# A change to a kernel

A Trainium2 kernel in raw Bass. Each change is traced through the code before it is run; then its result is given, and at the end why.

## The inputs

From the reference program:

~~~python
D_MODEL = 1024
BATCH = 1
SEQ = 512
DEPTH = 2
MEM_LEN = 256
D_FF = ((8 * D_MODEL // 3 + 255) // 256) * 256
D_MIX = D_MODEL
W_A = 3 * D_MIX // 8
W_B = 3 * D_MIX // 8
W_C = D_MIX - W_A - W_B
RG_BLOCK = 64
RG_HEADS = W_A // RG_BLOCK
RG_CONV_K = 4
RG_C = 8.0
GLA_HEADS = 4
GLA_DV = W_B // GLA_HEADS
GLA_DK = GLA_DV // 2
GLA_RANK = 16
GLA_TAU = 16.0
GLA_CHUNK = 64
CONV_K = 31
CONV_GROUPS = 4
XA_HEADS = 4
XA_HEAD_DIM = D_MODEL // XA_HEADS
ALPHA = (2.0 * DEPTH) ** 0.25
BETA = (8.0 * DEPTH) ** -0.25
EPS = 1e-5
SPLIT_SIZES = (W_A, W_A, GLA_HEADS * GLA_DK, GLA_HEADS * GLA_DK, W_B, W_B, GLA_RANK, 2 * W_C)
N_IN_COLS = 2 * W_A + 2 * GLA_HEADS * GLA_DK + 2 * W_B + GLA_RANK + 2 * W_C
kernel_name = "hybrid_rglru_gla_conformer_deepnorm"
~~~

The reference program's inputs, by name, type and shape:

~~~text
x: float32 [1, 512, 1024]
mem: float32 [1, 256, 1024]
ffn1_w_in: float32 [2, 1024, 5632]
ffn1_w_out: float32 [2, 2816, 1024]
ln1_g: float32 [2, 1024]
ln1_b: float32 [2, 1024]
mix_w_in: float32 [2, 1024, 2448]
rg_conv_w: float32 [2, 4, 384]
rg_conv_b: float32 [2, 384]
rg_w_r: float32 [2, 6, 64, 64]
rg_b_r: float32 [2, 384]
rg_w_i: float32 [2, 6, 64, 64]
rg_b_i: float32 [2, 384]
rg_lambda: float32 [2, 384]
gla_w_gate: float32 [2, 16, 192]
gla_b_gate: float32 [2, 192]
gla_norm_g: float32 [2, 96]
cv_dw_w: float32 [2, 31, 256]
cv_dw_b: float32 [2, 256]
cv_gn_g: float32 [2, 256]
cv_gn_b: float32 [2, 256]
mix_w_out: float32 [2, 1024, 1024]
ln2_g: float32 [2, 1024]
ln2_b: float32 [2, 1024]
xa_w_q: float32 [2, 1024, 1024]
xa_w_kv: float32 [2, 1024, 2048]
xa_w_o: float32 [2, 1024, 1024]
ln3_g: float32 [2, 1024]
ln3_b: float32 [2, 1024]
ffn2_w_in: float32 [2, 1024, 5632]
ffn2_w_out: float32 [2, 2816, 1024]
ln4_g: float32 [2, 1024]
ln4_b: float32 [2, 1024]
~~~

## The kernel

This version passes the check below. Parts that the changes do not touch are left out, as marked.

~~~python
import concourse.bass as bass
from concourse import mybir
from contextlib import ExitStack
F32 = mybir.dt.float32
F32R = mybir.dt.float32r
U32 = mybir.dt.uint32
ALU = mybir.AluOpType
ACT = mybir.ActivationFunctionType
AX = mybir.AxisListType
LAYERS = 2
SEQ = 512
D = 1024
# ... lines 13 to 15 left out
KT = D // P
# ... lines 17 to 21 left out
AT, CT = W_A // P, W_C // P
RG_K, CONV_K = 4, 31
# ... lines 24 to 26 left out
DVT = 3
MIXK = AT + HEADS + CT
MIXT = AT + DVT + CT
# ... lines 30 to 33 left out
S_IN = (0, 119)
S_OUT = (44, 163)
S_MIX, S_K, S_MIXOUT, S_V, S_Q, S_AO = 60, 79, 87, 95, 103, 111
# ... lines 37 to 39 left out
def slot_width(s):
    if S_OUT[0] <= s < S_MIX or s >= S_OUT[1]:
        return FT // 2 * P
    if S_MIX + V_SLOT <= s < S_MIX + V_SLOT + 2:
# ... lines 44 to 63 left out
def x_count(layer, n, k, h=0):
# ... lines 65 to 74 left out
V_DB = V_DW + CONV_K * CT
# ... lines 76 to 94 left out
def pieces(s):
    if S_MIXOUT <= s < S_V:
        return 2 + HEADS
    if s - S_MIX == MIX_SLOT["k", 0]:
        return 3
    return HEADS if s - S_MIX in [MIX_SLOT["g", j] for j in range(DVT)] else 1
# ... lines 101 to 116 left out
def hybrid_decoder(nc, x_in, mem_in, consts_in, vecs_in, mats_in, w_in1, w_out1, w_in2, w_out2,
                   w_mix, w_v, w_mixout, w_kv, w_q, w_o, out):
    ctx = ExitStack()
    with ctx:
        def sb(name, shape, dt=F32):
            return ctx.enter_context(nc.sbuf_tensor(name, shape, dt))
        def sem(name):
            return ctx.enter_context(nc.semaphore(name))
        x = sb("x", [P, KT, SEQ])
        act_hi = sb("act_hi", [P, KT, SEQ], F32R)
        act_lo = sb("act_lo", [P, KT, SEQ], F32R)
# ... lines 128 to 138 left out
        norm_gain = sb("norm_gain", [P, DVT])
        lam = sb("lam", [P, 13 * AT])
        with ExitStack() as part:
            h_hi = part.enter_context(nc.sbuf_tensor("h_hi", [P, FT, SEQ], F32R))
            h_lo = part.enter_context(nc.sbuf_tensor("h_lo", [P, FT, SEQ], F32R))
# ... lines 144 to 160 left out
        psum = ctx.enter_context(nc.psum_tensor("psum", [P, 8, SEQ], F32))
# ... lines 162 to 166 left out
        def bank(b, rows=P, cols=SEQ):
# ... lines 168 to 185 left out
        XA_W, U_W = SEQ + RG_K - 1, SEQ + CONV_K - 1
# ... lines 187 to 194 left out
        CC = [tile(18 + t) for t in range(CT)]
        SQ = [u_pad[:, t, 0:SEQ] for t in range(CT)]
# ... lines 197 to 217 left out
        def mixed_tile(k):
            kind, i = MIXED[k]
            return {"r": XC, "c": CC, "h": OO}[kind][i]
# ... lines 221 to 230 left out
        gate_silu = sem("gate_silu")
        h_made = sem("h_made")
        h_split = sem("h_split")
        z_added = sem("z_added")
        z_squared = sem("z_squared")
        z_summed = sem("z_summed")
        stats_ready = sem("stats_ready")
        var_ready = sem("var_ready")
        root_ready = sem("root_ready")
        half_done = sem("half_done")
        mean_squared = sem("mean_squared")
        y_centered = sem("y_centered")
        evac = sem("evac")
        lam_log, lam_q, lam_tanh, lam_ready = (sem("lam_log"), sem("lam_q"), sem("lam_tanh"),
                                               sem("lam_ready"))
        xc_ready = sem("xc_ready")
        rg_gate_ready = sem("rg_gate_ready")
        rg_gate_read = sem("rg_gate_read")
        rg_factors = sem("rg_factors")
        rg_scanned = sem("rg_scanned")
        gla_gate_ready = sem("gla_gate_ready")
        gla_log = sem("gla_log")
        gla_cum = sem("gla_cum")
        gla_exp = sem("gla_exp")
        gla_qk = sem("gla_qk")
        ktok_ready, ktok_read = sem("ktok_ready"), sem("ktok_read")
        u_ready, state_ready = sem("u_ready"), sem("state_ready")
        score_ready, score_masked = sem("score_ready"), sem("score_masked")
        o_ready, o_read = sem("o_ready"), sem("o_read")
        rms_ready, rms_root = sem("rms_ready"), sem("rms_root")
        conv_done = sem("conv_done")
        gn_mean, gn_centered, gn_squared = sem("gn_mean"), sem("gn_centered"), sem("gn_squared")
# ... lines 263 to 268 stand in the diff
        kv_split = sem("kv_split")
        q_hi_made, q_split = sem("q_hi_made"), sem("q_split")
        qk_ready = sem("qk_ready")
        max_ready = sem("max_ready")
        exp_ready = sem("exp_ready")
        probs_ready = sem("probs_ready")
        pT_ready, pT_hi_made, pT_split = sem("pT_ready"), sem("pT_hi_made"), sem("pT_split")
        ctx_ready, ctx_hi_made, ctx_split = sem("ctx_ready"), sem("ctx_hi_made"), sem("ctx_split")
        x_finished = sem("x_finished")
        out_stored = sem("out_stored")
        pool_wait_carrier, dve_wait_carrier = sem("pool_wait_carrier"), sem("dve_wait_carrier")
        block = ctx.enter_context(nc.Block())
        @block.sync
        def _(sp):
            def begin(layer, s):
                n = layer * SLOTS + s
                if n >= RAW:
                    sp.wait_ge(slot_split, n - RAW + 1)
                return raw[:, n % RAW, 0:slot_width(s)], raw_loaded[n % RAW]
            def rows(dram, n):
                return dram[bass.ds(n, 1)].rearrange("a p n -> (a p) n")
            def by_tile(t):
                return t.rearrange("p (k c) -> p k c", c=P)
            def load(dram, layer, s, i, per_layer):
                to, loaded = begin(layer, s)
                sp.dma_start(to, rows(dram, layer * per_layer + i)).then_inc(loaded, 16)
            def stage(dram, layer, s0, n, per_layer=None, first=0):
                for i in range(n):
                    load(dram, layer, s0 + i, first + i, per_layer or n)
            def mix_tile(layer, kind, i):
                return rows(w_mix, layer * len(MIX_TILES) + MIX_AT[kind, i])
            def first_keys(layer, s):
# ... lines 301 to 313 left out
            def mixed_weights(layer, s, m):
# ... lines 315 to 317 left out
                for h in range(HEADS):
                    sp.dma_start(by_tile(to[h * 32:(h + 1) * 32, AT * P:(AT + DVT) * P]),
                                 src[0:DV, (AT + h) * P:(AT + h + 1) * P].rearrange(
                                     "(j i) c -> i j c", j=DVT)).then_inc(loaded, 16)
                sp.dma_start(to[:, (AT + DVT) * P:MIXT * P],
                             src[:, (AT + HEADS) * P:MIXK * P]).then_inc(loaded, 16)
            for layer in range(0, LAYERS):
                stage(w_in1, layer, S_IN[0], 44)
                stage(w_out1, layer, S_OUT[0], 16)
                for s in range(MIX_SLOTS):
                    if V_SLOT <= s < V_SLOT + 2:
                        load(w_v, layer, S_MIX + s, s - V_SLOT, 2)
# ... lines 330 to 334 left out
                    if (kind, i) == ("k", 0):
                        first_keys(layer, S_MIX + s)
                    elif kind == "g":
                        head_gates(layer, S_MIX + s, i)
                    else:
                        load(w_mix, layer, S_MIX + s, MIX_AT[kind, i], len(MIX_TILES))
                stage(w_kv, layer, S_K, 8, 16)
                for m in range(KT):
                    mixed_weights(layer, S_MIXOUT + m, m)
                stage(w_kv, layer, S_V, 8, 16, 8)
                stage(w_q, layer, S_Q, 8)
                stage(w_o, layer, S_AO, 8)
                stage(w_in2, layer, S_IN[1], 44)
# ... lines 348 to 355 left out
        def _(pool):
            def split(layer, s):
                n = layer * SLOTS + s
                pool.wait_ge(w_hi_made, n + 1)
                width = slot_width(s)
                nc.gpsimd.tensor_tensor(w_lo[:, n % SPLIT, 0:width], raw[:, n % RAW, 0:width],
                                        w_hi[:, n % SPLIT, 0:width].bitcast(F32),
                                        ALU.subtract).then_inc(slot_split, 1)
            def split_first_x():
                for k in range(KT):
                    pool.wait_ge(x_hi_made, k + 1)
                    nc.gpsimd.tensor_tensor(act_lo[:, k, :], x[:, k, :],
                                            act_hi[:, k, :].bitcast(F32),
                                            ALU.subtract).then_inc(x_split, 1)
            def split_x(layer, n, h, k):
                cols = HALVES[h]
                pool.wait_ge(x_hi_made, x_count(layer, n, k + 1, h))
                nc.gpsimd.tensor_tensor(act_lo[:, k:k + 2, cols], x[:, k:k + 2, cols],
                                        act_hi[:, k:k + 2, cols].bitcast(F32),
                                        ALU.subtract).then_inc(x_split, 2)
            def after_norm(layer, s, x_layer, n):
                split(layer, s)
                split_x(x_layer, n, 0, 0)
                split(layer, s + 1)
                for h in range(2):
                    for k in range(0 if h else 2, KT, 2):
                        split_x(x_layer, n, h, k)
            def slots(layer, s0, s1):
                for s in range(s0, s1):
                    split(layer, s)
            for layer in range(0, LAYERS):
                if layer == 0:
                    slots(layer, 0, 2)
                    split_first_x()
                else:
# ... lines 391 to 403 stand in the diff
        def _(pe):
            def passes(o, a_hi, a_lo, b_hi, b_lo, start, stop):
                nc.tensor.matmul(o, a_hi, b_hi, start=start, stop=False)
                nc.tensor.matmul(o, a_hi, b_lo, start=False, stop=False)
                return nc.tensor.matmul(o, a_lo, b_hi, start=False, stop=stop)
            def weight(r, u):
                return w_hi[:, r, u * P:(u + 1) * P], w_lo[:, r, u * P:(u + 1) * P]
            def act(k):
                return act_hi[:, k, :], act_lo[:, k, :]
            def hi_ready(layer, s):
                pe.wait_ge(w_hi_made, layer * SLOTS + s + 1)
            def slot_ready(layer, s):
                pe.wait_ge(slot_split, layer * SLOTS + s + 1)
            def tile_of(layer, s, o, operand, n, start=True, stop=True, hi_arrived=None,
                        lo_arrived=None):
                r = ring(layer, s)
                hi_ready(layer, s)
                for k in range(n):
                    hi = weight(r, k)[0]
                    b_hi, b_lo = operand(k)
                    if hi_arrived:
                        hi_arrived(k)
                    nc.tensor.matmul(o, hi, b_hi, start=start and k == 0, stop=False)
                    if lo_arrived:
                        lo_arrived(k)
                    nc.tensor.matmul(o, hi, b_lo, start=False, stop=False)
                slot_ready(layer, s)
                for k in range(n):
                    last = nc.tensor.matmul(o, weight(r, k)[1], operand(k)[0],
                                            start=False, stop=stop and k == n - 1)
                last.then_inc(slot_multiplied, 1)
            def tokens_of(layer, s, n, outs, a_hi, a_lo, width, k0, summed=None):
# ... lines 436 to 452 left out
            def first_pair(layer, s, n, hi_arrived, lo_arrived, act=act):
                slot_ready(layer, s)
                slot_ready(layer, s + 1)
                for k in range(n):
# ... lines 457 to 462 left out
                    lo_arrived(k)
# ... lines 464 to 474 left out
            def first_pair_by_halves(layer, s, x_layer, n):
                def hi_by_hi(g, k, cols, start=False):
                    nc.tensor.matmul(psum[:, g, cols], weight(ring(layer, s + g), k)[0],
                                     act_hi[:, k, cols],
                                     start=start, stop=False)
                def lo_by_hi(g, k, cols):
                    nc.tensor.matmul(psum[:, g, cols], weight(ring(layer, s + g), k)[1],
                                     act_hi[:, k, cols],
                                     start=False, stop=False)
                def hi_by_lo(g, k, cols, stop=False):
                    return nc.tensor.matmul(psum[:, g, cols], weight(ring(layer, s + g), k)[0],
                                            act_lo[:, k, cols],
# ... lines 487 to 567 left out
            def ffn(layer, f, n):
                base = layer * (2 * FT) + f * FT
                def pair(i):
                    s = S_IN[f] + 2 * i
# ... lines 572 to 576 left out
                if f == 0 and layer == 0:
                    first_pair(layer, S_IN[f], KT, *first_x())
                elif f == 0:
                    first_pair_by_halves(layer, S_IN[f], layer - 1, 3)
                else:
                    first_pair_by_halves(layer, S_IN[f], layer, 2)
# ... lines 583 to 633 left out
            def mixer(layer):
                E = layer * EVACS
                def project(kind, i):
# ... lines 637 to 641 left out
                    tile_of(layer, S_MIX + MIX_SLOT[kind, i], bank(MIX_BANK[kind, i]), act, KT)
# ... lines 643 to 658 left out
                def values():
                    pe.wait_ge(rg_gate_read, layer * 6 + 6)
                    pe.wait_ge(gla_exp, layer * 2 + 2)
                    for s in range(2):
                        tokens_of(layer, S_MIX + V_SLOT + s, 4,
                                  [bank(4 + t, P, W_B) for t in range(TT)],
                                  act_hi, act_lo, W_B, s * 4)
# ... lines 666 to 704 left out
                def output(j):
# ... lines 706 to 724 left out
                    last.then_inc(o_ready, 1)
                def mean_squares():
                    pe.wait_ge(block32_set, 1)
                    for j in range(DVT):
                        pe.wait_ge(o_read, layer * DVT + j + 1)
                        last = nc.tensor.matmul(bank(4), block32[:, :], OSQ[j], start=j == 0,
                                                stop=j == DVT - 1)
                    last.then_inc(rms_ready, 1)
                def group_norm(t, source, ready, signal):
                    pe.wait_ge(ready, layer * CT + t + 1)
                    nc.tensor.matmul(bank(CONV_BANK[t]), block64, source[t],
                                     start=True, stop=True).then_inc(signal, 1)
                def memory_key(m):
                    if m == 0:
                        pe.wait_ge(mem_split, layer + 1)
                    if m < 2:
                        pe.wait_ge(evac, E + EV["ya", m + 1])
                    else:
                        pe.wait_ge(kv_read, layer * 12 + m - 1)
                    tile_of(layer, S_K + m, bank((m + 1) % 2, P, MEM),
                            lambda k: (mem_hi[:, k, :], mem_lo[:, k, :]), KT)
                first_pair_by_halves(layer, S_MIX, layer, 0)
                project("xa", 2)
                project("cg", 0)
                pe.wait_ge(vectors_loaded, (layer + 1) * VECTOR_LOADS * 16)
                project("ca", 0)
                recurrent_gates(0)
                recurrent_gates(1)
                project("k", 0)
                recurrent_gates(2)
                project("k", 1)
                linear_gates()
                project("q", 0)
                project("q", 1)
                project("cg", 1)
                project("ca", 1)
                values()
                project("g", 0)
                turned_keys()
                scores(0)
                project("g", 1)
                scores(1)
                update(0)
                update(1)
# ... lines 769 to 796 stand in the diff
                    tokens_of(layer, S_V + 4 * half + s, 2,
# ... lines 798 to 807 stand in the diff
                def q_tile(m):
                    if m >= 2:
                        pe.wait_ge(q_split, layer * KT + m - 1)
                    if m == 0:
                        pe.wait_ge(kv_read, layer * 12 + 11)
                        tile_of(layer, S_Q, bank(0), act, KT, True, True, *x_arrived(layer, 1))
                        return
                    if m == 1:
                        pe.wait_ge(kv_read, layer * 12 + 12)
                    tile_of(layer, S_Q + m, bank(m % 2), act, KT)
                def scores(h):
                    pe.wait_ge(kv_split, layer * 2 + 2)
                    pe.wait_ge(q_split, layer * KT + 2 * h + 2)
                    if h >= 1:
                        pe.wait_ge(exp_ready, layer * XH + h)
                    for t in range(TT):
                        o = psum[:, 2 + t // 2, t % 2 * MEM:(t % 2 + 1) * MEM]
                        cols = slice(t * P, (t + 1) * P)
                        for u in range(2):
                            k = 2 * h + u
                            last = passes(o, q_hi[:, k, cols], q_lo[:, k, cols],
                                          kT_hi[:, k, :], kT_lo[:, k, :], u == 0, u == 1)
                    last.then_inc(qk_ready, 1)
                def turn(h):
                    pe.wait_ge(probs_ready, layer * XH + h + 1)
                    if h >= 1:
                        pe.wait_ge(pT_split, layer * XH + h)
                    for t in range(TT):
                        for m in range(2):
                            last = nc.tensor.transpose(psum[:, 4 + m, t * P:(t + 1) * P],
                                                       probs[:, h % 2, t, m * P:(m + 1) * P], ident)
                    last.then_inc(pT_ready, 1)
# ... lines 840 to 903 left out
        def _(act):
# ... lines 905 to 921 left out
            def step(layer, s):
                w_hi_of(layer * SLOTS + s + SPLIT)
            w_hi_of(0)
            w_hi_of(1)
            for k in range(KT):
                act.wait_ge(x_loaded[k // 2], 16)
                A(act_hi[:, k, :], x[:, k, :], ACT.Copy).then_inc(x_hi_made, 1)
# ... lines 929 to 948 left out
            def scaled(layer, n, k):
                affine(layer, n, k, slice(0, SEQ))
                act.drain()
                A(act_hi[:, k, :], x[:, k, :], ACT.Copy).then_inc(x_hi_made, 1)
            def scaled_pair(layer, n, h, k):
# ... lines 954 to 960 left out
                A(act_hi[:, k:k + 2, cols], x[:, k:k + 2, cols], ACT.Copy).then_inc(x_hi_made, 2)
# ... lines 962 to 976 left out
            def ffn(layer, f, n):
                base = layer * (2 * FT) + f * FT
                s0 = layer * SLOTS + S_IN[f]
# ... lines 980 to 1011 left out
            def mixer(layer):
                def read(kind, i):
                    step(layer, S_MIX + MIX_SLOT[kind, i])
# ... lines 1015 to 1025 left out
                def square_o(j):
                    act.wait_ge(o_ready, layer * DVT + j + 1)
                    A(OSQ[j], bank(5 + j), ACT.Square).then_inc(o_read, 1)
# ... lines 1029 to 1033 left out
                def group_square(t):
                    act.wait_ge(gn_centered, layer * CT + t + 1)
                    A(SQ[t], CC[t], ACT.Square).then_inc(gn_squared, 1)
                def group_root(t):
                    act.wait_ge(gn_var, layer * CT + t + 1)
                    A(SQ[t], bank(CONV_BANK[t]), ACT.Abs_reciprocal_sqrt, bias=small[:, 47:48])
                    act.drain()
                    A(GN_ROOT2[t], SQ[t], ACT.Square).then_inc(gn_root, 1)
                def group_silu(t):
                    act.wait_ge(gn_scaled, layer * CT + t + 1)
                    A(CC[t], CC[t], ACT.Silu, scale=vec(V_GG + t), bias=vec(V_GB + t))
                def memory_key(m):
                    step(layer, S_K + m)
                    A(k_st[:, m, :], bank((m + 1) % 2, P, MEM), ACT.Copy).then_inc(kv_read, 1)
                def hi(k):
                    kind, i = MIXED[k]
                    if kind == "r":
                        act.wait_ge(rg_mixed, layer * AT + i + 1)
                    if kind == "h":
                        act.wait_ge(head_mixed, layer * DVT + i + 1)
                    A(act_hi[:, k, :], mixed_tile(k), ACT.Copy).then_inc(mixed_hi, 1)
                for t in range(AT):
                    A(xa_pad[:, t, RG_K - 1:], read("xa", t), ACT.Copy).then_inc(evac, 1)
                A(CC[0], read("cg", 0), ACT.Sigmoid).then_inc(evac, 1)
                step(layer, S_MIX + MIX_SLOT["ca", 0])
# ... lines 1059 to 1071 left out
                    A(CU[g], bank(6 + g), ACT.Abs, bias=vec(V_BG + g))
                    A(bank(6 + g), bank(6 + g), ACT.Identity, bias=vec(V_BG + g))
                act.drain()
                for g in range(2):
                    A(CU[g], CU[g], ACT.Exp, scale=-1.0)
                act.drain()
                for g in range(2):
                    A(CU[g], CU[g], ACT.Ln, bias=1.0).then_inc(gla_log, 1)
                A(QQ[0], read("q", 0), ACT.Copy).then_inc(evac, 1)
                for t in range(AT):
                    A(RR[t], TH[t], ACT.Sqrt).then_inc(rg_factors, 1)
                for g in range(2):
                    act.wait_ge(gla_cum, layer * 2 + g + 1)
                    A(EB[g], bank(6 + g), ACT.Exp, scale=1 / 16)
                    A(KI[g], bank(6 + g), ACT.Exp, scale=-1 / 16)
                    if g:
                        A(QQ[1], read("q", 1), ACT.Copy).then_inc(evac, 1)
                    A(GP[g], GP[g], ACT.Exp, scale=1 / 16).then_inc(gla_exp, 1)
                A(CC[1], read("cg", 1), ACT.Sigmoid).then_inc(evac, 1)
                step(layer, S_MIX + MIX_SLOT["ca", 1])
                for s in range(2):
                    step(layer, S_MIX + V_SLOT + s)
                for t in range(TT):
                    A(v_tok[:, t, :], bank(4 + t, P, W_B), ACT.Copy).then_inc(evac, 1)
                A(GG[0], read("g", 0), ACT.Silu).then_inc(evac, 1)
                act.wait_ge(ktok_ready, layer + 1)
                A(k_tok[:, :, :].rearrange("p t e -> p (t e)"),
                  psum[:, 6:8, :].rearrange("p b s -> p (b s)"), ACT.Copy).then_inc(ktok_read, 1)
                A(GG[1], read("g", 1), ACT.Silu).then_inc(evac, 1)
                act.wait_ge(gla_qk, layer * 2 + 2)
                A(GG[2], read("g", 2), ACT.Silu).then_inc(evac, 1)
                act.wait_ge(score_ready, layer * 2 + 2)
# ... lines 1104 to 1154 stand in the diff
                A(v_st[:, 1, SEQ:], bank(V_BANK[1] + 1), ACT.Copy).then_inc(kv_read, 1)
                act.wait_ge(kv_split, layer * 2 + 2)
                def q_tile(m):
                    step(layer, S_Q + m)
                    A(q_hi[:, m, :], bank(m % 2), ACT.Copy).then_inc(q_hi_made, 1)
                def exps(h):
                    act.wait_ge(max_ready, layer * XH + h + 1)
                    if h >= 2:
                        act.wait_ge(pT_ready, layer * XH + h - 1)
                    for t in range(TT):
                        last = A(probs[:, h % 2, t, :],
                                 psum[:, 2 + t // 2, t % 2 * MEM:(t % 2 + 1) * MEM],
                                 ACT.Exp, scale=XSCALE,
                                 bias=small[:, 24 + h % 2 * 4 + t:25 + h % 2 * 4 + t],
                                 accum_out=small[:, 32 + h % 2 * 4 + t:33 + h % 2 * 4 + t])
                    last.then_inc(exp_ready, 1)
                def turned(h):
                    act.wait_ge(pT_ready, layer * XH + h + 1)
                    if h >= 1:
                        act.wait_ge(ctx_ready, layer * KT + 2 * h)
                    A(pT_hi[:, :, :], psum[:, 4:6, :], ACT.Copy).then_inc(pT_hi_made, 1)
                def context(h):
                    for e in range(2):
                        act.wait_ge(ctx_ready, layer * KT + 2 * h + e + 1)
                        A(q_hi[:, 2 * h + e, :], bank(6 + e), ACT.Copy).then_inc(ctx_hi_made, 1)
                for m in range(3):
                    q_tile(m)
                for h in range(XH - 1):
                    exps(h)
                    if h >= 1:
                        context(h - 1)
                    q_tile(2 * h + 3)
# ... lines 1187 to 1194 left out
                for m in range(KT - 2):
                    step(layer, S_AO + m)
# ... lines 1197 to 1202 left out
                scaled_by_halves(layer, 2, layer * SLOTS + S_IN[1], square_b)
            for layer in range(0, LAYERS):
# ... lines 1205 to 1214 left out
                for h in range(HEADS):
                    act.dma_start(norm_gain[h * 32:(h + 1) * 32, :].rearrange("i (j n) -> i j n", n=1),
                                  gain.rearrange("(j i) n -> i j n", j=DVT),
# ... lines 1218 to 1224 left out
        def _(dve):
# ... lines 1226 to 1257 left out
            def variance(layer, n, h, eps):
                v = var[:, tokens_in(n, h)]
                V.tensor_tensor(v, square_mean_of(n, h), v, ALU.subtract)
# ... lines 1261 to 1270 left out
            def norm(layer, n, eps):
                def centered(k):
                    V.tensor_tensor(x[:, k, :], x[:, k, :], mean_of(n, 0), ALU.subtract)
                dve.wait_ge(mean_squared, group(layer, n, 0))
                for k in range(2):
                    centered(k)
                variance(layer, n, 0, eps)
                for k in range(2, KT // 2):
                    centered(k)
                scale(layer, n, 0)
                for k in range(KT):
                    if k >= KT // 2:
                        centered(k)
# ... lines 1284 to 1286 left out
            def centered_pair(n, h, k):
                cols = HALVES[h]
                m = mean_of(n, h).rearrange("p (a s) -> p a s", a=1).to_broadcast([P, 2, HALF])
                V.tensor_tensor(x[:, k:k + 2, cols], x[:, k:k + 2, cols], m, ALU.subtract)
# ... lines 1291 to 1310 left out
            def ffn(layer, f, n):
                base = layer * (2 * FT) + f * FT
                for i in range(FT):
                    h, hi, lo = work[:, 2 + i % 2, :], h_hi[:, i, :], h_lo[:, i, :]
                    done(layer, S_IN[f] + 2 * i + 1)
# ... lines 1316 to 1319 left out
                    V.tensor_copy(hi, h)
                    dve.drain()
                    V.tensor_tensor(lo, h, hi.bitcast(F32), ALU.subtract).then_inc(h_split, 1)
# ... lines 1323 to 1332 left out
            def decay_rates(layer):
# ... lines 1334 to 1345 left out
                V.tensor_tensor(l(8), l(6), l(3), ALU.subtract)
# ... lines 1347 to 1358 left out
            def mixer(layer):
# ... lines 1360 to 1374 left out
                def gated_input(t):
                    done(layer, S_MIX + MIX_SLOT["ca", t])
                    dve.wait_ge(evac, E + EV["cg", t])
                    V.tensor_tensor(u_pad[:, t, CONV_K - 1:], CC[t], bank(CONV_BANK[t]), ALU.mult)
                def taps(t, j0, j1):
                    total = bank(CONV_BANK[t])
                    for j in range(j0, j1):
                        dve.drain()
                        w = vec(V_DW + j * CT + t)
                        if j == 0:
                            V.tensor_scalar(total, u_pad[:, t, 0:SEQ], w, vec(V_DB + t),
                                            ALU.mult, ALU.add)
                        elif j < CONV_K - 1:
                            V.scalar_tensor_tensor(total, u_pad[:, t, j:j + SEQ], w, total,
                                                   ALU.mult, ALU.add)
                        else:
                            V.scalar_tensor_tensor(CC[t], u_pad[:, t, j:j + SEQ], w, total,
                                                   ALU.mult, ALU.add).then_inc(conv_done, 1)
# ... lines 1393 to 1403 left out
                def decays(g):
                    b = bank(6 + g)
                    dve.wait_ge(gla_log, layer * 2 + g + 1)
                    V.scalar_tensor_tensor(b, b, 0.0, CU[g], ALU.min, ALU.subtract)
                    dve.drain()
                    V.tensor_tensor_scan(b, not_start, b, 0.0, ALU.mult, ALU.add)
                    dve.drain()
                    c = b.rearrange("p (n c) -> p n c", c=CHUNK)
                    end = ends[:, g * NCHUNK:(g + 1) * NCHUNK].rearrange("p (n c) -> p n c", c=1)
                    V.tensor_copy(end, c[:, :, CHUNK - 1:CHUNK])
                    dve.drain()
                    V.tensor_tensor(GP[g].rearrange("p (n c) -> p n c", c=CHUNK),
                                    end.to_broadcast([P, NCHUNK, CHUNK]), c,
                                    ALU.subtract).then_inc(gla_cum, 1)
                def decayed(g):
                    dve.wait_ge(gla_exp, layer * 2 + g + 1)
                    V.scalar_tensor_tensor(QQ[g], QQ[g], DK ** -0.5, EB[g], ALU.mult, ALU.mult)
                    V.tensor_tensor(KI[g], KK[g], KI[g], ALU.mult)
                    V.tensor_tensor(GP[g], KK[g], GP[g], ALU.mult).then_inc(gla_qk, 1)
                def next_state(n):
                    dve.drain()
                    dve.wait_ge(u_ready, layer * (NCHUNK - 1) + n + 1)
                    for g in range(2):
                        u = psum[:, U_BANK[n % 4], g * DV:(g + 1) * DV]
                        if n == 0:
                            last = V.tensor_copy(state[:, 0, g, :], u)
                        else:
                            e = (n + 1) * CHUNK - 1
                            last = V.scalar_tensor_tensor(state[:, n, g, :], state[:, n - 1, g, :],
                                                          EB[g][:, e:e + 1], u, ALU.mult, ALU.add)
                    last.then_inc(state_ready, 1)
                def mask(g):
                    dve.wait_ge(score_ready, layer * 2 + g + 1)
                    m = score_mask.rearrange("p (a c) -> p a c", a=1).to_broadcast([P, 2 * TT, P])
                    V.copy_predicated(SCORES[g].rearrange("p (t c) -> p t c", c=P), m,
                                      psum[:, 4:6, :].rearrange("p b (t c) -> p (b t) c", c=P)
                                      ).then_inc(score_masked, 1)
                def gated_head(j):
                    dve.wait_ge(evac, E + EV["g", j])
                    dve.wait_ge(o_ready, layer * DVT + j + 1)
                    V.scalar_tensor_tensor(OO[j], bank(5 + j), norm_gain[:, j:j + 1], GG[j], ALU.mult,
                                           ALU.mult)
                def normed_heads():
                    b = bank(4)
                    dve.wait_ge(rms_root, layer + 1)
                    V.scalar_tensor_tensor(b, b, EPS, RS2, ALU.add, ALU.mult)
                    dve.drain()
                    V.scalar_tensor_tensor(b, b, -3.0, RS, ALU.add, ALU.mult)
                    dve.drain()
                    for j in range(DVT):
                        V.scalar_tensor_tensor(OO[j], OO[j], -0.5, b, ALU.mult,
                                               ALU.mult).then_inc(head_mixed, 1)
                def split_memory():
                    dve.wait_ge(mem_hi_made, layer + 1)
                    V.tensor_tensor(mem_lo, mem_raw, mem_hi.bitcast(F32),
                                    ALU.subtract).then_inc(mem_split, 1)
                def recurrent(t):
                    dve.wait_ge(evac, E + EV["ya", t])
                    V.tensor_tensor(XC[t], XC[t], YA[t], ALU.mult).then_inc(rg_mixed, 1)
                def centered(t):
                    dve.wait_ge(gn_mean, layer * CT + t + 1)
                    V.tensor_tensor(CC[t], CC[t], bank(CONV_BANK[t]), ALU.subtract).then_inc(
                        gn_centered, 1)
                def grouped(t):
                    b = bank(CONV_BANK[t])
                    dve.wait_ge(gn_root, layer * CT + t + 1)
                    V.scalar_tensor_tensor(b, b, EPS, GN_ROOT2[t], ALU.add, ALU.mult)
                    dve.drain()
                    V.scalar_tensor_tensor(b, b, -3.0, SQ[t], ALU.add, ALU.mult)
                    dve.drain()
                    V.scalar_tensor_tensor(CC[t], CC[t], -0.5, b, ALU.mult, ALU.mult).then_inc(
                        gn_scaled, 1)
                dve.wait_ge(vectors_loaded, (layer + 1) * VECTOR_LOADS * 16)
                V.memset(xa_pad[:, :, 0:RG_K - 1], 0.0)
                V.memset(u_pad[:, :, 0:CONV_K - 1], 0.0)
                V.memset(SCORES[0], 0.0)
                V.memset(SCORES[1], 0.0)
                for t in range(AT):
                    short_conv(t)
                gated_input(0)
                taps(0, 0, 24)
                for g in range(2):
                    decays(g)
                scanned(0)
                for g in range(2):
                    decayed(g)
                for t in range(1, AT):
# ... lines 1491 to 1518 stand in the diff
                                    ALU.subtract).then_inc(kv_split, 1)
                residual(layer, 1, S_MIXOUT, 1, ALPHA, {3: keys_hi, 5: keys_lo})
            def attention(layer):
                norm(layer, 1, EPS)
                for k in range(KT):
                    dve.wait_ge(x_hi_made, x_count(layer, 1, k))
                    V.tensor_tensor(act_lo[:, k, :], x[:, k, :], act_hi[:, k, :].bitcast(F32),
                                    ALU.subtract).then_inc(x_split, 1)
                dve.wait_ge(kv_read, layer * 12 + 12)
                V.tensor_copy(v_hi, v_st)
                dve.drain()
                V.tensor_tensor(v_lo, v_st, v_hi.bitcast(F32), ALU.subtract).then_inc(kv_split, 1)
                def q_tile(m):
                    dve.wait_ge(q_hi_made, layer * KT + m + 1)
                    V.tensor_tensor(q_lo[:, m, :], bank(m % 2), q_hi[:, m, :].bitcast(F32),
                                    ALU.subtract).then_inc(q_split, 1)
                def softmax(h):
                    dve.wait_ge(qk_ready, layer * XH + h + 1)
                    c = 24 + h % 2 * 4
                    V.reduce_max(small[:, 40:44], psum[:, 2:4, :].rearrange(
                        "p a (t m) -> p (a t) m", m=MEM), AX.X)
                    dve.drain()
                    V.tensor_scalar(small[:, c:c + 4], small[:, 40:44], -XSCALE, None,
                                    ALU.mult).then_inc(max_ready, 1)
                    c = 32 + h % 2 * 4
                    dve.wait_ge(exp_ready, layer * XH + h + 1)
                    V.reciprocal(small[:, c:c + 4], small[:, c:c + 4])
                    dve.drain()
                    for t in range(TT):
                        last = V.tensor_scalar(probs[:, h % 2, t, :], probs[:, h % 2, t, :],
                                               small[:, c + t:c + t + 1], None, ALU.mult)
                    last.then_inc(probs_ready, 1)
                def turned(h):
                    dve.wait_ge(pT_hi_made, layer * XH + h + 1)
                    V.tensor_tensor(pT_lo[:, :, :], psum[:, 4:6, :], pT_hi[:, :, :].bitcast(F32),
                                    ALU.subtract).then_inc(pT_split, 1)
                def context(h):
                    for e in range(2):
                        dve.wait_ge(ctx_hi_made, layer * KT + 2 * h + e + 1)
                        V.tensor_tensor(q_lo[:, 2 * h + e, :], bank(6 + e),
                                        q_hi[:, 2 * h + e, :].bitcast(F32),
                                        ALU.subtract).then_inc(ctx_split, 1)
# ... lines 1561 to 1588 left out
def kernel(**inputs):
# ... lines 1590 to 1645 left out
    for j in range(CONV_K):
# ... lines 1647 to 1684 left out
~~~

## The check

Each version is built for the chip and then run in the instruction-level simulator with its race detector on. The run must end, and the outputs must be finite and agree with the reference within bounds. A version can fail by a data race, a semaphore race, a deadlock, NaN or inf, wrong values, a read of memory that it has not written, or a refusal by the build. The simulator fills memory that was never written with NaN and refuses most reads of bytes that still belong to an earlier tile. The race detector takes semaphore waits and drains, with what follows from them, as order. Queue order serves between TensorE's matmuls and transposes, except in the row-tile case below; on another engine it does not order a compute instruction's write after an earlier compute instruction's read, whatever the distance. It also counts as data races, when nothing orders them, two engines on one PSUM bank and 32-partition quadrant, reads included; two matmuls from different row tiles of one tiling mode into one bank and quadrant; and two Pool instructions in which different Q7 cores both read or both write the same 16 partitions, the cores being counted from each operand's start partition. A wait on an engine's compute instruction covers its earlier compute instructions. Most reads of SBUF or PSUM bytes last written under another tensor's name are refused, padding included.

## Change 1, to the kernel above

~~~diff
--- before.py
+++ after.py
@@ -263,6 +263,7 @@
         gn_var, gn_root, gn_scaled = sem("gn_var"), sem("gn_root"), sem("gn_scaled")
         rg_mixed, head_mixed = sem("rg_mixed"), sem("head_mixed")
         mixed_hi, mixed_split = sem("mixed_hi"), sem("mixed_split")
+        mixed_lo_made = sem("mixed_lo_made")
         mem_hi_made, mem_split = sem("mem_hi_made"), sem("mem_split")
         kv_read = sem("kv_read")
         v_summed = sem("v_summed")
@@ -391,13 +392,14 @@
                     after_norm(layer, 0, layer - 1, 3)
                 slots(layer, 2, S_MIX)
                 after_norm(layer, S_MIX, layer, 0)
-                slots(layer, S_MIX + 2, S_MIXOUT + 1)
-                for k in range(MIXT):
+                slots(layer, S_MIX + 2, S_K + 2)
+                for k in range(AT):
+                    split(layer, S_K + 2 + k)
                     pool.wait_ge(mixed_hi, layer * MIXT + k + 1)
                     nc.gpsimd.tensor_tensor(act_lo[:, k, :], mixed_tile(k),
                                             act_hi[:, k, :].bitcast(F32),
                                             ALU.subtract).then_inc(mixed_split, 1)
-                slots(layer, S_MIXOUT + 1, S_IN[1])
+                slots(layer, S_K + 2 + AT, S_IN[1])
                 after_norm(layer, S_IN[1], layer, 2)
                 slots(layer, S_IN[1] + 2, SLOTS)
         @block.tensor
@@ -769,28 +771,29 @@
                 project("g", 2)
                 for n in range(2, NCHUNK - 1):
                     update(n)
+                group_norm(0, CC, conv_done, gn_mean)
                 project("ya", 0)
                 for j in range(DVT):
                     output(j)
+                group_norm(0, SQ, gn_squared, gn_var)
                 project("ya", 1)
                 mean_squares()
                 project("ya", 2)
                 memory_key(0)
-                group_norm(0, CC, conv_done, gn_mean)
+                group_norm(1, CC, conv_done, gn_mean)
                 memory_key(1)
-                memory_key(2)
-                group_norm(0, SQ, gn_squared, gn_var)
-                memory_key(3)
-                group_norm(1, CC, conv_done, gn_mean)
-                memory_key(4)
-                memory_key(5)
                 group_norm(1, SQ, gn_squared, gn_var)
-                memory_key(6)
-                memory_key(7)
+                for m in range(2, KT):
+                    memory_key(m)
+                def mixed_lo(k):
+                    if k < AT:
+                        pe.wait_ge(mixed_split, layer * AT + k + 1)
+                    else:
+                        pe.wait_ge(mixed_lo_made, layer * (MIXT - AT) + k - AT + 1)
                 pe.wait_ge(kv_read, layer * 12 + 8)
                 tile_of(layer, S_MIXOUT, bank(0), act, MIXT,
                         hi_arrived=lambda k: pe.wait_ge(mixed_hi, layer * MIXT + k + 1),
-                        lo_arrived=lambda k: pe.wait_ge(mixed_split, layer * MIXT + k + 1))
+                        lo_arrived=mixed_lo)
                 out_rest(layer, S_MIXOUT, 1, MIXT, act, 1, KT)
             def attention(layer):
                 def memory_values(half, s):
@@ -798,10 +801,11 @@
                               [bank(V_BANK[half] + m) for m in range(2)],
                               mem_hi, mem_lo, SEQ, s * 2, v_summed if s == 3 else None)
                 memory_values(0, 0)
+                memory_values(0, 1)
                 stats_first(layer, 1, 0)
                 stats_rest(layer, 1, 0)
-                for s in range(1, 4):
-                    memory_values(0, s)
+                memory_values(0, 2)
+                memory_values(0, 3)
                 pe.wait_ge(z_added, z_count(layer, 1, KT - 1))
                 for s in range(4):
                     memory_values(1, s)
@@ -1104,51 +1108,52 @@
                 act.wait_ge(mem_loaded, layer * 16 + 16)
                 A(mem_hi, mem_raw, ACT.Copy).then_inc(mem_hi_made, 1)
                 act.wait_ge(rg_scanned, layer * AT + AT)
+                group_square(0)
                 gelu(0)
                 for j in range(DVT):
                     square_o(j)
                 gelu(1)
+                group_root(0)
                 head_root()
                 gelu(2)
                 memory_key(0)
-                group_square(0)
+                hi(0)
+                group_square(1)
                 memory_key(1)
-                for k in range(3):
-                    hi(k)
+                hi(1)
+                hi(2)
                 memory_key(2)
-                group_root(0)
-                for k in range(3, 6):
-                    hi(k)
+                hi(3)
+                group_root(1)
                 memory_key(3)
-                group_square(1)
+                hi(4)
+                hi(5)
                 memory_key(4)
-                memory_key(5)
-                group_root(1)
-                memory_key(6)
                 group_silu(0)
                 group_silu(1)
                 act.drain()
-                memory_key(7)
+                memory_key(5)
                 hi(6)
                 hi(7)
+                memory_key(6)
+                memory_key(7)
                 root_table()
                 for m in range(KT):
                     step(layer, S_MIXOUT + m)
                     square(layer, 1, m, m, slice(0, SEQ))
             def attention(layer):
                 step(layer, S_V)
+                step(layer, S_V + 1)
                 square_of_mean(layer, 1, 0)
                 root(layer, 1, 0)
-                step(layer, S_V + 1)
                 for k in range(KT):
+                    if k in (0, 1, 3, 5):
+                        step(layer, S_V + 2 + (k + 1) // 2)
                     scaled(layer, 1, k)
-                    if k in (1, 3, 5):
-                        step(layer, S_V + 2 + k // 2)
-                    if k == 3:
+                    if k == 4:
                         for m in range(2):
                             A(v_st[:, m, 0:SEQ], bank(V_BANK[0] + m), ACT.Copy).then_inc(kv_read, 1)
-                for s in range(5, 7):
-                    step(layer, S_V + s)
+                step(layer, S_V + 6)
                 act.wait_ge(v_summed, layer * 2 + 2)
                 A(v_st[:, 0, SEQ:], bank(V_BANK[1]), ACT.Copy).then_inc(kv_read, 1)
                 step(layer, S_V + 7)
@@ -1491,28 +1496,31 @@
                     scanned(t)
                 taps(0, 24, CONV_K)
                 gated_input(1)
-                taps(1, 0, 8)
+                taps(1, 0, 4)
                 mask(0)
                 mask(1)
-                split_memory()
-                taps(1, 8, 12)
                 for n in range(NCHUNK - 1):
                     next_state(n)
-                taps(1, 12, 21)
+                centered(0)
+                taps(1, 4, 12)
+                split_memory()
+                taps(1, 12, CONV_K)
                 recurrent(0)
-                centered(0)
                 for j in range(DVT):
                     gated_head(j)
                 recurrent(1)
+                centered(1)
                 normed_heads()
-                taps(1, 21, CONV_K)
+                grouped(0)
                 recurrent(2)
-                centered(1)
-                grouped(0)
                 grouped(1)
+                for k in range(AT, MIXT):
+                    dve.wait_ge(mixed_hi, layer * MIXT + k + 1)
+                    V.tensor_tensor(act_lo[:, k, :], mixed_tile(k), act_hi[:, k, :].bitcast(F32),
+                                    ALU.subtract).then_inc(mixed_lo_made, 1)
                 def keys_hi():
                     dve.wait_ge(kv_read, layer * 12 + 8)
-                    dve.wait_ge(mixed_split, layer * MIXT + MIXT)
+                    dve.wait_ge(mixed_split, layer * AT + AT)
                     V.tensor_copy(kT_hi, k_st)
                 def keys_lo():
                     V.tensor_tensor(kT_lo, k_st, kT_hi.bitcast(F32),
~~~

### Trace

1. The diff, hunk by hunk.
- Hunk 1: new semaphore `mixed_lo_made`.
- Hunk 2 (Pool): the `act_lo` splits shrink from MIXT=8 to AT=3 tiles, interleaved with weight slots 81, 82, 83; `mixed_split` now counts 3 a layer.
- Hunk 3 (PE mixer): the four `group_norm` matmuls on `bank(CONV_BANK[t])` move earlier; `mixed_lo` waits on two semaphores.
- Hunk 4 (PE attention): `memory_values(0, 1)` moves before the statistics.
- Hunk 5 (ACT): `group_square`, `group_root`, `group_silu`, `hi`, `memory_key` and the steps for slots 96 to 100 are reordered; the `v_st` copy moves from k==3 to k==4.
- Hunk 6 (DVE): taps, `centered`, `grouped`, `split_memory` reordered; five `act_lo[:, 3..7]` subtractions added; `keys_hi` waits on the new count.

2. Counts. AT=3, CT=2, DVT=3, MIXT=8. Pool increments `mixed_split` 3 times a layer; PE waits 1..3 in layer 0 and 4..6 in layer 1; `keys_hi` waits 3 and 6. DVE increments `mixed_lo_made` 5 times; PE waits 1..5 and 6..10. Each semaphore has one incrementing engine. Pool slots: 62..80, then 81, 82, 83, then 84..118, each once and in order, so `slot_split` counts as before.

3. New DVE subtractions. They read `mixed_tile(k)` and `act_hi[:, k]` after `dve.wait_ge(mixed_hi, layer * MIXT + k + 1)`. ACT issues `hi` in order 0..7, so the count names the tile. `hi(3..5)` waits `head_mixed`; `hi(6)`, `hi(7)` follow `group_silu` and `act.drain()`. Do the writes to `act_lo` race with PE's last read in `project("ya", 2)`? `hi(0)` follows `gelu(2)` on ACT; the body of `gelu` is left out, and `memory_key(0)` with its `step` of the later slot 79 also stands before `hi(0)`, then reads the result of that slot, so it must wait for its matmuls. All operands are SBUF and four bytes wide, as in the existing DVE line in `attention`, and none needs PSUM.

4. Group 0 chain for deadlock. PE `group_norm(0, CC)` needs `conv_done` 1, given by `taps(0, 24, CONV_K)` before `mask` and `next_state`. DVE `centered(0)` then follows; ACT `group_square(0)` comes after the `mem_hi` copy and before `gelu(0)`. PE runs `project("ya", 0)`, `output(0..2)`, then waits `gn_squared` 1. The outputs need states and masks, all issued before `centered(0)`. `split_memory` needs `mem_hi_made`, incremented before `group_square(0)`. No cycle closes here, provided the unprinted `step` for the ya slots needs no more than SPLIT slots ahead.

5. Later chain. ACT: `square_o`, `gelu(1)`, `group_root(0)` (needs `gn_var` 1, issued before `project("ya", 1)`), `head_root`, `gelu(2)`, `memory_key(0)`, `hi(0)`, `group_square(1)` needing `gn_centered` 2. DVE: `recurrent(0)`, `gated_head`, `recurrent(1)`, `centered(1)` needing `gn_mean` 2. PE gives that after `memory_key(0)`, which needs `mem_split`, `evac` ya 1, and slot 79 made and split; Pool reaches slot 80 without a `mixed_hi` wait. `project("ya", 2)` and `mean_squares` need nothing printed from DVE after `centered(1)`. So `centered(1)`, then `normed_heads`, `grouped(0)`, `recurrent(2)` proceed.

6. Pool interleave. `split(81)` precedes the wait on `mixed_hi` 1; `split(82)` precedes `mixed_hi` 2; `split(83)` precedes `mixed_hi` 3; slot 84 follows. ACT `memory_key(m)` makes the hi of slot 79+m+SPLIT. ACT `memory_key(1)` needs PE slot 80 only; `hi(1)`, `hi(2)` come before `memory_key(2)`; `hi(0)` before `memory_key(1)`. Does `w_hi_of` need a raw load gated by `slot_split >= n - RAW + 1`? At `memory_key(0)`, slot 79+SPLIT needs split of 79+SPLIT-RAW, at most 79 when RAW is at least SPLIT; the two opening `w_hi_of(0)`, `w_hi_of(1)` suggest SPLIT=2. `split(81)` is made at `memory_key(0)`, `split(82)` at `memory_key(1)`, `split(83)` at `memory_key(2)`, and Pool has passed its waits each time. The interleave resolves.

7. `SQ[t] = u_pad[:, t, 0:SEQ]` is overwritten by ACT `group_square(t)`. The last tap reading `u_pad[:, t]` increments `conv_done`, then `gn_mean`, `gn_centered`: ordered for both t. `group_root` overwrites SQ after `gn_var`, which is the matmul that reads it.

8. PSUM bank `CONV_BANK[t]`. Its values are left out. The accumulator occupies it from `gated_input(t)` on, so between taps and `grouped(t)` its life in the old order spanned the new one: bank 0's life shrinks, and bank 1's runs from `gated_input(1)` to an earlier end. Within the bank: last tap, `conv_done`, matmul, `gn_mean`, `centered`, `gn_centered`, `gn_squared`, matmul, `gn_var`, `group_root`, `gn_root`, `grouped`. Every hand-over is a wait. The Trainium skill's page PSUM — Partial Sum Buffer warns that `start=True` clears the bits of the whole bank, which harms nothing, as each matmul is a single group.

9. `GN_ROOT2[t]`, written by ACT in `group_root(t)`, now earlier. Its definition is left out, so what it aliases cannot be settled. `group_root(0)` moves from after `head_root`, `gelu(2)` and `hi(0..2)` to just after `gelu(1)`. At that point its knowledge of DVE extends to `centered(0)` through `gn_centered` 1, and of PE to `gn_var` 1, hence past `output(0..2)` but not `mean_squares`. A tile such as QQ, SCORES or EB, last read by the outputs or `next_state`, would be covered. A tile such as OSQ or YA would not. `group_root(1)` waits `gn_var` 2, which is past `mean_squares` and `centered(1)`.

10. DVE same-engine neighbours. `centered(0)` writes CC[0] in place, last written by the final tap; the wait on `gn_mean` derives from `conv_done` and covers it. `centered(1)` likewise. `grouped(0)` reads CC[0] after `gn_root`, which derives from `gn_centered`. `normed_heads` reads OO written by `gated_head`: `recurrent(1)` and `centered(1)` stand between; `centered(0)` formerly preceded `gated_head`, so the only old order was through `rms_root` and unprinted lines. In the new order ACT `head_root` follows `group_root(0)` and waits `rms_ready`. Bank 5+j read by both `square_o` and `gated_head`: `gated_head` follows `recurrent(0)`, waiting `evac` ya 0 from `gelu(0)`, which precedes `square_o` in both versions, so any ordering lies in unprinted lines. One old difference is tested: `centered(0)` before `gated_head` waited `gn_mean` 1, issued after `mean_squares`, which waits `o_read` 1..3. That chain ordered ACT `square_o(j)` reading `bank(5 + j)` before DVE `gated_head(j)` reading it.

11. The new order of that pair. `gated_head(j)` waits `evac` of g j and `o_ready` j+1, the same wait as `square_o(j)`. Before it DVE waits `evac` ya 0 (`gelu(0)`, before `square_o`), `gn_mean` 1 (now issued before the outputs) and `mem_hi_made`. None derives from `o_read`. Conversely `square_o` knows DVE only up to `centered(0)`. Both read all 128 partitions of banks 5, 6, 7 with no order, and the check counts two engines reading one bank and quadrant as a race; the PSUM page reports read-against-read collisions likewise.

12. Attention. ACT steps 95, 96, 97, 98, 99 (k=3), 100 (k=5), 101, 102 stay in sequence; the `v_st` copy at k==4 follows step 99, past slot 98's matmuls. `keys_hi` follows DVE's own subtractions; whether `kT_hi` aliases those tiles is left out.

13. Weighing. Counts match and no deadlock appears. The pair `square_o`/`gated_head` on banks 5 to 7 has lost its ordering chain on every schedule, in layer 0. The `GN_ROOT2` and `kT_hi` aliases are only possible faults. A PSUM data race is expected.

Verdict before the run: it fails with a data race (chance of passing: 10 in 100).

### Result

The version failed with a data race.

~~~text
PsumBankConflict: PSUM bank conflict (core 0): DVE READ(psum) and the earlier Activation READ(psum) both use PSUM bank 5, partitions 0-31, and nothing orders them: the earlier instruction is Activation instruction #218 and engine DVE is only synchronized with Activation instructions through #217.
Prior Instruction I-14091 : ACT Activation wait:S[o_ready]>=1 out=[dt.float32@tmp_set+12352:[[22528, 128], [1, 512]]] in=[dt.float32@psum_set+2560:[[4096, 128], [1, 512]], 0, 1, 0] func=ActivationFunctionType.Square  update:S[o_read]++1
Current Instruction I-16425 : DVE TensorScalarPtr wait:S[o_ready]>=1 out=[dt.float32@tmp_set+4672:[[22528, 128], [1, 512]]] in=[dt.float32@psum_set+2560:[[4096, 128], [1, 512]], dt.float32@norm_gain_set:[[3, 128], [1, 1]], dt.float32@tmp_set+21504:[[22528, 128], [1, 512]]] op0=AluOpType.mult reverse0=False op1=AluOpType.mult reverse1=False apply_transpose=False is_tensor_scalar_addr=False is_scalar_tensor_tensor=True is_tensor_tensor_scan=False negate_second_output=False 
~~~

## Trying a fix

Steps 10 and 11 found this: Activation #218, waiting `o_ready` 1, is `square_o(0)`; the DVE instruction is `gated_head(0)`, synchronized only through #217. Both read bank 5; moving `centered(0)` removed the order. Each `gated_head(j)` needs its own `o_read` wait, covering banks 5 to 7.

~~~diff
--- before.py
+++ after.py
@@ -1447,4 +1447,5 @@
                     dve.wait_ge(evac, E + EV["g", j])
                     dve.wait_ge(o_ready, layer * DVT + j + 1)
+                    dve.wait_ge(o_read, layer * DVT + j + 1)
                     V.scalar_tensor_tensor(OO[j], bank(5 + j), norm_gain[:, j:j + 1], GG[j], ALU.mult,
                                            ALU.mult)
~~~

`square_o(j)` increments `o_read` once, so count `layer * DVT + j + 1` puts each DVE read after its Activation read. The Activation engine reaches those squares after `gelu(0)` without needing `gated_head`, so no printed cycle closes. Later increments follow the counted ones on the same engine. The left-out `GN_ROOT2` aliases, or another order that rested on the moved `gn_mean` wait, may still hide a second fault; a pass is somewhat more likely than not. Chance of passing: 66 in 100.

The patched version passed the check.

The run confirms that the added `o_read` wait suffices in the simulator; the patched version was not run on a chip. It cures the fault for banks 5 to 7 and gives up no part of the change. The `o_ready` wait beside it is now redundant, since `square_o(j)` takes it first. "moving `centered(0)` removed the order" is false: it still precedes `gated_head`; the moved `group_norm(0, CC, conv_done, gn_mean)` removed it. Nor must each `gated_head(j)` have its own wait: one wait for all three increments before the loop would also give the order. The `GN_ROOT2` doubt, and the claim about what follows `gelu(0)`, rested on left-out lines.

## Why change 1 failed

The rule stands in the check and in the Trainium skill's page PSUM — Partial Sum Buffer: two engines may not use one bank and quadrant without order, reads included. Before the change, the `gn_mean` wait in `centered(0)` protected the heads, because PE issued that matmul after `mean_squares`, which waits for the `o_read` increments of all three squares. On a chip, overlapping reads would do harm: that page reports a collision error and mostly wrong data for a ScalarE read against a VectorE read.

The trace in hindsight. Steps 10 and 11 decided it. Two clauses in step 10 are false. One is "any ordering lies in unprinted lines"; the old order lay in printed lines, as the same step then shows. The other is that the only old order between `gated_head` and `normed_heads` was through `rms_root` and unprinted lines: `normed_heads` prints two `dve.drain()` calls before it reads `OO[j]`, and these order it in both versions.

Steps 3, 4, 6, 8, 9 and 12 rested on left-out lines; SPLIT=2 and RAW at least SPLIT were guesses. The patched version, which passed, adds only the wait in `gated_head`, so the `GN_ROOT2` and `kT_hi` alias doubts and the deadlock questions of steps 4 to 6 raise no fault in the simulator.

To carry over. When instructions are reordered across engines in raw Bass, find every PSUM bank and 32-partition quadrant that two engines use, reads included, and trace which chain of waits, direct or indirect, ordered the two uses. Then check that this chain still holds after the move, or that another order takes its place.
